# A change to a kernel

A Trainium2 kernel in raw Bass. Each change is traced through the code before it is run; then its result is given, and at the end why.

## The inputs

From the reference program:

~~~python
D_MODEL = 1024
BATCH = 1
SEQ = 256
DEPTH = 2
HEAD_DIM = 64
MOBA_HEADS = 8
MOBA_BLOCK = 256
MOBA_TOPK = 3
MOBA_Q_CHUNK = 32
FOX_HEADS = 8
FOX_Q_BLOCK = 128
POOL_WINDOWS = (2, 4, 8, 16)
POOL_GROUP = 128
POOL_WIDTH = POOL_GROUP * len(POOL_WINDOWS)
MEM_HEADS = 4
MEM_HEAD_DIM = 128
MEM_LEN = 256
ROPE_THETA = 500000.0
ROT_DIM = HEAD_DIM // 4
N_BRANCH = 4
BRANCH_WIDTH = 512
D_FF = 2816
RMS_EPS = 1e-6
NEG_INF = -1e30
MOBA_WIDTH = MOBA_HEADS * HEAD_DIM
FOX_WIDTH = FOX_HEADS * HEAD_DIM
MEM_WIDTH = MEM_HEADS * MEM_HEAD_DIM
IN_SIZES = (3 * MOBA_WIDTH, 3 * FOX_WIDTH, FOX_HEADS, POOL_WIDTH, MEM_WIDTH, N_BRANCH * D_MODEL)
IN_SPLITS = tuple(sum(IN_SIZES[:i + 1]) for i in range(len(IN_SIZES) - 1))
D_IN = sum(IN_SIZES)
kernel_name = 'hybrid_moba_pool_fox_memory_macaron'
_drawn_inputs = setup_inputs
def setup_inputs(seed: int = 0) -> dict:
    key = jax.random.key(seed)
    ks = jax.random.split(key, 26)
    f32 = jnp.float32
    def dense(k, shape, fan_in):
        return jax.random.normal(k, shape, f32) * (fan_in ** -0.5)
    def gain(k, shape):
        return 1.0 + 0.05 * jax.random.normal(k, shape, f32)
    x = jax.random.normal(ks[0], (BATCH, SEQ, D_MODEL), f32)
    mem = jax.random.normal(ks[1], (BATCH, MEM_LEN, D_MODEL), f32)
    offsets = jax.random.randint(ks[2], (BATCH, 1), 0, 1024, dtype=jnp.int32)
    positions = offsets + jnp.arange(SEQ, dtype=jnp.int32)[None, :]
    L = DEPTH
    return {
        'x': x,
        'mem': mem,
        'positions': positions,
        'norm_ffn1': gain(ks[3], (L, D_MODEL)),
        'w_ffn1_in': dense(ks[4], (L, D_MODEL, 2 * D_FF), D_MODEL),
        'w_ffn1_out': dense(ks[5], (L, D_FF, D_MODEL), D_FF),
        'norm_mix': gain(ks[6], (L, D_MODEL)),
        'w_in': dense(ks[7], (L, D_MODEL, D_IN), D_MODEL),
        'b_forget': jax.random.uniform(ks[8], (L, FOX_HEADS), f32, 1.0, 5.0),
        'moba_q_gain': gain(ks[9], (L, HEAD_DIM)),
        'moba_k_gain': gain(ks[10], (L, HEAD_DIM)),
        'fox_q_gain': gain(ks[11], (L, HEAD_DIM)),
        'fox_k_gain': gain(ks[12], (L, HEAD_DIM)),
        'norm_mem': gain(ks[13], (L, D_MODEL)),
        'w_mem_kv': dense(ks[14], (L, D_MODEL, 2 * MEM_WIDTH), D_MODEL),
        'mem_q_gain': gain(ks[15], (L, MEM_HEAD_DIM)),
        'mem_k_gain': gain(ks[16], (L, MEM_HEAD_DIM)),
        'pool_mix': dense(ks[17], (L, len(POOL_WINDOWS), POOL_GROUP, POOL_GROUP), POOL_GROUP),
        'pool_scale': gain(ks[18], (L, POOL_WIDTH)),
        'w_branch': dense(ks[19], (L, N_BRANCH, BRANCH_WIDTH, D_MODEL), BRANCH_WIDTH),
        'w_out': dense(ks[20], (L, D_MODEL, D_MODEL), D_MODEL),
        'norm_ffn2': gain(ks[21], (L, D_MODEL)),
        'w_ffn2_in': dense(ks[22], (L, D_MODEL, 2 * D_FF), D_MODEL),
        'w_ffn2_out': dense(ks[23], (L, D_FF, D_MODEL), D_FF),
    }
def setup_inputs(seed=0):
    import zlib
    import numpy as np
    out = dict(_drawn_inputs(seed))
    spreads = {}
    factors = {'moba_q_gain': 8.0,
     'moba_k_gain': 8.0,
     'fox_q_gain': 5.616,
     'fox_k_gain': 6.667,
     'norm_mem': 8.0,
     'mem_q_gain': 8.0,
     'mem_k_gain': 8.0}
    for name, (base, spread) in spreads.items():
        noise = np.random.default_rng([zlib.crc32(name.encode()), seed]).standard_normal(out[name].shape)
        drawn = base * np.exp(spread * noise) if base else spread * noise
        out[name] = __import__('jax').numpy.asarray(drawn.astype(out[name].dtype))
    for name, factor in factors.items():
        out[name] = (out[name] * factor).astype(out[name].dtype)
    return out
~~~

## The kernel

This version passes the check below. Parts that the changes do not touch are left out, as marked.

~~~python
from contextlib import ExitStack
import numpy as np
import concourse.bass as bass
from concourse import mybir
F32 = mybir.dt.float32
F32R = mybir.dt.float32r
I32 = mybir.dt.int32
ACT = mybir.ActivationFunctionType
ALU = mybir.AluOpType
AX = mybir.AxisListType
P = 128
DEPTH, SEQ, DM, DFF = 2, 256, 1024, 2816
NT = SEQ // P
KC = DM // P
FC = DFF // P
HD, NH = 64, 8
MHD, MH = 128, 4
BW, BC = 512, 4
EPS = 1e-6
# ... lines 20 to 27 left out
FFN_STEPS = FC + FC // 2
TOP = 2
FFN1_0 = TOP
MIX0 = FFN1_0 + FFN_STEPS
MIX = []
TOP_MIX = [("mk", None, -1, 0), ("mk", None, -1, 1)]
def _blocks():
    b = 1
    def proj(kind, arg=None):
        nonlocal b
        MIX.append((kind, arg, b, 0))
        MIX.append((kind, arg, b, 1))
        b += 1
# ... lines 41 to 49 stand in the diff
    for dh in range(2):
        MIX.append(("y", (1, dh), b + 1 + dh, 0))
    b += 3
    for n in (0, 2, 3):
        for dh in range(2):
            proj("gate", (n, dh))
# ... lines 56 to 59 left out
    return b
N_BLOCKS = _blocks()
FFN2_0 = MIX0 + len(MIX)
# ... lines 63 to 76 stand in the diff
for s, task in [
    (_step_of("mv"), ("norm", None)),
# ... lines 79 to 91 stand in the diff
    (_step_of("gate", (0, 0), 1), ("oT", 1)),
    (_step_of("y", (0, 0)), ("qkT", 2)),
    (_step_of("gate", (0, 1)), ("scores", 4)),
    (_step_of("y", (0, 1)), ("probsT", 4)),
    (_step_of("gate", (2, 0)), ("values", 4)), (_step_of("gate", (2, 0)), ("scores", 5)),
    (_step_of("y", (2, 0)), ("probsT", 5)),
    (_step_of("gate", (2, 1)), ("values", 5)),
    (_step_of("y", (2, 1)), ("oT", 2)),
    (_step_of("gate", (3, 1)), ("zT", 0)),
    (_step_of("out", 0), ("zT", 1)),
# ... lines 102 to 107 stand in the diff
        self.sem, self.per_layer, self.credit = sem, per_layer, credit
    def at(self, layer, count):
        return layer * self.per_layer + (self.credit + count)
def build(nc, x_d, mem_d, w1i_d, w1o_d, win_d, wkv_d, pmix_d, wbr_d, wout_d, w2i_d, w2o_d,
          gains_d, pos_d, const_d, freq_d, out_d):
    ctx = ExitStack()
    with ctx:
        def sb(name, shape, dt=F32, scope=ctx):
            return scope.enter_context(nc.sbuf_tensor(name, shape, dt))
# ... lines 117 to 134 left out
        ss = sb("ss", [P, NT, 2])
        ms = sb("ms", [P, 16])
        rs = sb("rs", [P, 16])
        ra = sb("ra", [P, 16])
        rb = sb("rb", [P, 16])
        hss = sb("hss", [P, 16])
        mx = sb("mx", [P, 8])
        nmx = sb("nmx", [P, 8])
        den = sb("den", [P, 8])
        rden = sb("rden", [P, 8])
        fz = sb("fz", [P, NT, NH])
        fna = sb("fna", [P, NT, NH])
        fe = sb("fe", [P, NT, NH])
        fl = sb("fl", [P, NT, NH])
        lf = sb("lf", [P, NT, NH])
        negc = sb("negc", [NH, SEQ])
        x = sb("x", [P, NT, DM])
        memN = sb("memN", [P, KC, SEQ])
# ... lines 153 to 161 left out
        mem_n = qk[:, :, :, :].rearrange("p a t c -> p a (t c)")
        vals = sb("vals", [P, 3, NT, BW])
        qkT_buf = sb("qkT", [P, 2, 2, BC, SEQ])
# ... lines 165 to 169 left out
        gate = sb("gate", [P, 2, NT, BW])
        xn = gate[:, :, :, :].rearrange("p a t c -> p a (t c)")
        with ExitStack() as early:
            memx = sb("memx", [P, NT, DM], F32, early)
        brT = [[sb(f"brT{i}_{part}", [P, BC, SEQ], F32R) for part in ("hi", "lo")] for i in range(2)]
# ... lines 175 to 177 left out
        z = sb("z", [P, NT, DM])
        rot = z[:, 1, 0:4 * NT * NH * 8].rearrange("p (i t h d) -> p i t h d", i=4, t=NT, h=NH)
        bank = [ctx.enter_context(nc.psum_tensor(f"bank{i}", [P, 512], F32)) for i in range(8)]
        def tally(name, per_layer, credit=0):
            return Tally(ctx.enter_context(nc.semaphore(name)), per_layer, credit)
        setup_loads = ctx.enter_context(nc.semaphore("setup_loads"))
        x_loaded = ctx.enter_context(nc.semaphore("x_loaded"))
        setup_step = ctx.enter_context(nc.semaphore("setup_step"))
        stored = ctx.enter_context(nc.semaphore("stored"))
# ... lines 187 to 190 left out
        mem_loaded = [ctx.enter_context(nc.semaphore(f"mem_loaded{t}")) for t in range(NT)]
        ident_loaded = ctx.enter_context(nc.semaphore("ident_loaded"))
        gains_loaded = ctx.enter_context(nc.semaphore("gains_loaded"))
        mem_squares = ctx.enter_context(nc.semaphore("mem_squares"))
# ... lines 195 to 201 stand in the diff
        ang_ready = tally("ang_ready", 2)
        trig_done = tally("trig_done", 2)
        own_ready = tally("own_ready", 1)
        x_ready = tally("x_ready", 12, 1)
        sumsq = tally("sumsq", 12)
# ... lines 207 to 215 left out
        taken_act = tally("taken_act", sum(k in BY_ACT for k in BLOCK_KIND.values()))
        taken_dve = tally("taken_dve", sum(k not in BY_ACT for k in BLOCK_KIND.values()))
# ... lines 218 to 240 left out
        def unit_words(step, k):
            local = step - (FFN1_0 if step < MIX0 else FFN2_0)
            if (step < MIX0 or step >= FFN2_0) and 0 <= local < FC:
                i, half = divmod(local, 2)
# ... lines 245 to 266 left out
        def _(sp):
            for t in range(NT):
                sp.dma_start(memx[:, t, :], mem_d[0, t * P:(t + 1) * P, :]).then_inc(mem_loaded[t], 16)
            sp.dma_start(x[:, :, :], x_d[0].rearrange("(t p) d -> p t d", p=P)).then_inc(x_loaded, 16)
# ... lines 271 to 295 left out
            with sp.Fori(0, DEPTH) as L:
                for i, (kind, arg, b, half) in enumerate(TOP_MIX + MIX):
# ... lines 298 to 319 left out
                    else:
                        at = {"qa": 0, "ka": BW, "va": 2 * BW, "qc": 3 * BW, "kc": 4 * BW, "vc": 5 * BW,
                              "pu": IN_POOL, "qm": IN_MEMQ}.get(kind)
                        if kind == "gate":
                            at = IN_GATE + arg[0] * DM + arg[1] * BW
# ... lines 325 to 333 left out
        def _(pe):
# ... lines 335 to 342 left out
            def norm_transposes(L, index, banks, by_tile, tiles=(0, 1)):
                for t in tiles:
                    for kc in range(KC):
                        if t == 0 and not by_tile and kc == 0:
                            pe.wait_ge(xn_ready.sem, xn_ready.at(L, 4 * index + 4))
                        if by_tile and kc % 4 == 0:
                            pe.wait_ge(xn_ready.sem, xn_ready.at(L, 4 * index + 2 * t + kc // 4 + 1))
# ... lines 350 to 353 left out
            def hidden(L, base, first_chunk, norm):
                def body(j, c):
                    n = 2 * (base + c)
# ... lines 357 to 363 stand in the diff
                        for kc in range(KC):
                            if c == 0 and k == 0 and kc % 2 == 0:
                                pe.wait_ge(h_ready.sem, h_ready.at(L, 4 * norm + kc // 2 + 1))
# ... lines 367 to 370 left out
            def rows(L, steps, acts, first, last, before_end=None):
                units = [(step, k) for step in steps for k in range(2)]
                def product(t, u):
# ... lines 374 to 376 left out
                    for (ap, wp) in ((0, 0), (0, 1), (1, 0)):
                        for half in range(2):
                            mm = pe.matmul(bank[4 + 2 * t + half][:, :], a[ap], w[wp][:, half * 512:(half + 1) * 512],
# ... lines 380 to 404 left out
            def heads(L, g):
                br = g // 2
                buf = qkT_buf[:, br % 2]
                odd = g % 2
                hs = [(2 * c + odd, c, HD * odd) for c in range(BC)] if br < 2 else [(h, h, 0) for h in (2 * odd, 2 * odd + 1)]
                return br, buf, hs
            def task(L, stage, arg):
# ... lines 412 to 418 stand in the diff
                    if arg == 2:
                        pe.wait_ge(split_lo.sem, split_lo.at(L, 2 * SPLITS.index("o1") + 2))
# ... lines 421 to 427 left out
                elif stage == "scores":
                    br, buf, hs = heads(L, arg)
                    pe.wait_ge(qT_ready.sem, qT_ready.at(L, br + 1))
                    pe.wait_ge(kT_ready.sem, kT_ready.at(L, br + 1))
# ... lines 432 to 434 left out
                    if arg == 3:
                        pe.wait_ge(split_lo.sem, split_lo.at(L, 2 * SPLITS.index("mixed") + 2))
                    for i, (h, c, p) in enumerate(hs):
                        q, k = buf[p:p + (HD if br < 2 else MHD), 0, c, :], buf[p:p + (HD if br < 2 else MHD), 1, c, :]
                        if br < 2:
# ... lines 440 to 443 left out
                        for out, t, keys in outs:
                            mm = pe.matmul(out, q[:, t * P:(t + 1) * P], k[:, 0:keys], start=True, stop=br != 1)
                            if br == 1:
                                mm = pe.matmul(out, ident[0:NH, h:h + 1].to_broadcast([NH, P]), negc[:, 0:keys], start=False, stop=True)
                    mm.then_inc(scores_ready.sem, 1)
                elif stage == "probsT":
                    br, buf, hs = heads(L, arg)
                    pe.wait_ge(probs_ready.sem, probs_ready.at(L, arg + 1))
                    for i in range(len(hs)):
                        if br < 2:
# ... lines 454 to 460 left out
                    mm.then_inc(pT_ps.sem, 1)
                elif stage == "values":
# ... lines 463 to 469 stand in the diff
                        pe.wait_ge(fna_ready.sem, fna_ready.at(L, 1))
                    if arg == 4:
                        pe.wait_ge(kT_ready.sem, kT_ready.at(L, 3))
                    for i, (h, c, p) in enumerate(hs):
                        if br < 2:
                            for t in range(NT):
                                out = bank[7][:, t * SEQ + i * HD:t * SEQ + (i + 1) * HD]
                                for kt in range(t + 1):
                                    mm = pe.matmul(out, pT[:, t + kt, i * P:(i + 1) * P], vals[:, br, kt, h * HD:(h + 1) * HD],
# ... lines 479 to 486 left out
                elif stage == "cumsum":
                    pe.wait_ge(lf_ready.sem, lf_ready.at(L, 1))
                    pe.wait_ge(pT_act.sem, pT_act.at(L, 2))
# ... lines 490 to 496 stand in the diff
                        out = bank[4 + g // 2][:, (g % 2) * SEQ:(g % 2 + 1) * SEQ]
                        pe.matmul(out, qk[:, 1, 0, g * P:(g + 1) * P], band[:, g, 0:SEQ], start=True, stop=False)
# ... lines 499 to 502 left out
                elif stage in ("oT", "zT"):
                    if stage == "oT":
# ... lines 505 to 509 left out
                            pe.wait_ge(pT_dve.sem, pT_dve.at(L, 4))
                        if arg == 2:
# ... lines 512 to 518 stand in the diff
                            pe.wait_ge(split_lo.sem, split_lo.at(L, 2 * SPLITS.index("o2") + 2))
                    for c in range(BC):
                        for t in range(NT):
# ... lines 522 to 525 left out
            def dense(L, s, kind, arg, b, half):
                    if b is not None and b >= 3 and half == 0:
                        by_act, count = taken_before(b - 2)
                        sig = taken_act if by_act else taken_dve
                        pe.wait_ge(sig.sem, sig.at(L, count))
                    if kind == "y":
                        pe.wait_ge(split_lo.sem, split_lo.at(L, 2 * SPLITS.index({0: "o0", 1: "mixed", 2: "o1", 3: "o2"}[arg[0]]) + 2))
                        acts = brT[{1: 0, 0: 1, 2: 0, 3: 1}[arg[0]]]
                    elif kind in ("mk", "mv"):
# ... lines 535 to 549 left out
                    elif kind == "mixing":
                        pe.wait_ge(split_lo.sem, split_lo.at(L, 2 * SPLITS.index("pooled") + 2))
# ... lines 552 to 560 left out
                    elif kind == "out":
                        if arg % 2 == 0:
                            pe.wait_ge(split_lo.sem, split_lo.at(L, 2 * SPLITS.index("z0" if arg == 0 else "z1") + 2))
# ... lines 564 to 568 left out
                    else:
                        nk = BC if kind == "y" else KC
                        for k in range(2):
                            wait_unit(L, 2 * s + k)
                            w = [unit_slot(part, s, k).rearrange("p (k c) -> p k c", k=2) for part in range(2)]
                            for kk in range(2):
                                kc = 4 * half + 2 * k + kk
                                if kind == "mk" and kc % 2 == 0:
# ... lines 577 to 583 left out
            def mixer(L):
                for i, (kind, arg, b, half) in enumerate(MIX):
                    dense(L, MIX0 + i, kind, arg, b, half)
                    for stage, targ in TASKS.get(MIX0 + i, ()):
# ... lines 588 to 590 left out
            for t in range(NT):
                pe.wait_ge(mem_rows, t + 1)
                for kc in range(KC):
                    at = (kc % 2) * SEQ + t * P
# ... lines 595 to 601 stand in the diff
                norm_transposes(L, 0, 4, True)
                dense(L, 1, "mk", None, -1, 1)
                feed_forward(L, 0, FFN1_0)
# ... lines 605 to 611 left out
        HEAD_DST = {"mk": (kmem, MH), "qa": (qk[:, 0], NH), "ka": (qk[:, 1], NH), "qc": (qk[:, 0], NH),
                    "kc": (qk[:, 1], NH), "qm": (qk[:, 0], MH)}
        GATES = [arg for kind, arg, _, _ in MIX if kind == "y"]
        def banks_of(s):
            b = TOP_MIX[s][2] if s < TOP else MIX[s - MIX0][2]
# ... lines 617 to 620 left out
        def _(act):
# ... lines 622 to 628 left out
            def norm(L, index, t, ready):
                for half in range(2):
                    if L is not None:
                        act.wait_ge(x_ready.sem, x_ready.at(L, ready if index == 0 else ready + 2 * t + half + 1))
                    at = slice(half * 512, (half + 1) * 512)
                    act.activation(xn[:, t, at], x[:, t, at], ACT.Square, accum_out=ss[:, t, half:half + 1]).then_inc(sumsq.sem, 1)
            def norm_hi(L, index, banks):
                if index == 0:
                    act.wait_ge(own_ready.sem, own_ready.at(L, 1))
                for b in range(4):
                    act.wait_ge(xnT.sem, xnT.at(L, 4 * index + b + 1))
# ... lines 640 to 673 left out
            def feed_forward(L, which, base):
# ... lines 675 to 687 left out
                else:
                    norm(L, 3, 0, 8)
            def split(L, name):
                dst, first, factor = split_target(name)
                at = 2 * PS_ORDER.index(name)
# ... lines 693 to 696 left out
            def task(L, stage, arg):
                if stage == "norm":
                    norm_hi(L, 1, 4)
                elif stage == "qkT":
# ... lines 701 to 706 left out
                elif stage == "scores":
                    act.wait_ge(max_ready.sem, max_ready.at(L, arg + 1))
                    if arg < 4:
                        for i in range(4):
                            for t in range(NT):
                                p = probs[:, i * P:(i + 1) * P] if t == 0 else probs[:, 512 + i * SEQ:512 + (i + 1) * SEQ]
                                last = act.activation(p, p, ACT.Exp, bias=nmx[:, 4 * t + i:4 * t + i + 1], scale=HD ** -0.5,
                                                      accum_out=den[:, 4 * t + i:4 * t + i + 1])
                    else:
                        act.wait_ge(pT_ps.sem, pT_ps.at(L, arg))
                        for i in range(2):
                            for t in range(NT):
                                last = act.activation(probs[:, t * 512 + i * SEQ:t * 512 + (i + 1) * SEQ],
                                                      bank[4 + t][:, i * SEQ:(i + 1) * SEQ], ACT.Exp,
                                                      bias=nmx[:, 2 * t + i:2 * t + i + 1], scale=MHD ** -0.5,
                                                      accum_out=den[:, 2 * t + i:2 * t + i + 1])
                    last.then_inc(probs_ready.sem, 1)
                elif stage == "probsT":
                    act.wait_ge(pT_ps.sem, pT_ps.at(L, arg + 1))
                    act.activation(pT[:, 0, :], bank[4][:, :], ACT.Copy).then_inc(pT_act.sem, 1)
                elif stage == "pool":
# ... lines 728 to 732 left out
            def serve(L, s, kind, arg, half):
                if kind == "f":
                    act.wait_ge(fna_ready.sem, fna_ready.at(L, 1))
                    act.activation(fe[:, :, :], fna[:, :, :], ACT.Exp).then_inc(fe_done.sem, 1)
                    act.wait_ge(fe_done.sem, fe_done.at(L, 1))
                    act.activation(fl[:, :, :], fe[:, :, :], ACT.Ln, bias=1.0).then_inc(fl_done.sem, 1)
                elif kind == "mixing":
                    for b in range(2):
                        act.wait_ge(used.sem, used.at(L, 2 * s + b + 1))
                        for g in (2 * b, 2 * b + 1):
                            last = act.activation(brT[0][0][:, g, :], bank[6 + b][:, (g % 2) * SEQ:(g % 2 + 1) * SEQ], ACT.Copy,
                                                  scale=gain(POOL_AT + g))
                        last.then_inc(split_hi.sem, 1)
                elif half == 1 and kind != "out":
                    act.wait_ge(used.sem, used.at(L, 2 * s + 2))
                    banks = banks_of(s)
# ... lines 749 to 755 stand in the diff
                    elif kind in BY_ACT:
                        if kind == "pu":
                            act.wait_ge(qkT_ps.sem, qkT_ps.at(L, 2))
                        dst = qk[:, 1] if kind == "pu" else vals[:, {"va": 0, "vc": 1, "mv": 2}[kind]]
                        for t in range(NT):
                            last = act.activation(dst[:, t, :], banks[t][:, :], ACT.Copy)
                        last.then_inc(taken_act.sem, 1)
                    else:
                        if kind in ("qc", "kc", "qm"):
                            act.wait_ge(qkT_ps.sem, qkT_ps.at(L, 2 if kind == "qm" else 1))
                        dst, heads = HEAD_DST[kind]
                        for t in range(NT):
                            act.activation(dst[:, t, :], banks[t][:, :], ACT.Square).then_inc(squares.sem, 1)
            def mixer(L):
                for i, (kind, arg, b, half) in enumerate(MIX):
                    if (kind, arg) == ("out", 2):
                        break
                    ahead(L, MIX0 + i)
                    serve(L, MIX0 + i, kind, arg, half)
                    for stage, targ in TASKS.get(MIX0 + i, ()):
# ... lines 776 to 779 left out
            act.dma_start(const[:, P:], const_d[:, P:]).then_inc(setup_loads, 16)
            act.dma_start(freq[:, :], freq_d).then_inc(setup_loads, 16)
            act.dma_start(pos_i[:, :], pos_d).then_inc(setup_loads, 16)
# ... lines 783 to 797 stand in the diff
                norm(L, 0, 1, 0)
                for k in range(2):
# ... lines 800 to 803 left out
                serve(L, 1, "mk", None, 1)
# ... lines 805 to 809 left out
        def _(dve):
            links, setups = [0], [0]
            def link(L, ins):
                if L is None:
                    setups[0] += 1
                    ins.then_inc(setup_step, 1)
                    dve.wait_ge(setup_step, setups[0])
                else:
                    links[0] += 1
                    ins.then_inc(vlink.sem, 1)
                    dve.wait_ge(vlink.sem, vlink.at(L, links[0]))
            def lo(L, step, k, j=None):
                done = hi_done.at(L, 2 * step + k + 1)
                dve.wait_ge(hi_done.sem, done if j is None else done + 8 * j)
                _, view, _ = unit_words(step, k)
                dve.tensor_tensor(unit_out(1, step, k), view, unit_out(0, step, k).bitcast(F32), ALU.subtract)\
                    .then_inc(lo_done.sem, 1)
            def newton(L, r, m, n):
                link(L, dve.tensor_scalar(r.bitcast(I32), m.bitcast(I32), -0.5, 1597463007.0, ALU.mult, ALU.add))
# ... lines 829 to 838 left out
            def norm(L, index, t):
                layer = 0 if L is None else L
                dve.wait_ge(sumsq.sem, sumsq.at(layer, 4 * index + 2 * t + 1))
                link(L, dve.tensor_scalar(ms[:, 0:1], ss[:, t, 0:1], 0.5 / DM, 0.5 * EPS, ALU.mult, ALU.add))
                dve.wait_ge(sumsq.sem, sumsq.at(layer, 4 * index + 2 * t + 2))
                link(L, dve.scalar_tensor_tensor(ms[:, 0:1], ss[:, t, 1:2], 0.5 / DM, ms[:, 0:1], ALU.mult, ALU.add))
                newton_row(L)
                for half in range(2):
                    at = slice(half * 512, (half + 1) * 512)
                    dve.tensor_scalar(xn[:, t, at], x[:, t, at], rs[:, 0:1], -1.0, ALU.mult, ALU.mult).then_inc(xn_ready.sem, 1)
            def norm_lo(L, index, banks):
                for b in range(4):
                    dve.wait_ge(h_hi.sem, h_hi.at(L, 4 * index + b + 1))
                    for kc in (2 * b, 2 * b + 1):
                        last = dve.scalar_tensor_tensor(hT[1][:, kc, :], bank[banks + b][:, (kc % 2) * SEQ:(kc % 2 + 1) * SEQ],
                                                        gain(NORM_AT + index * KC + kc), hT[0][:, kc, :].bitcast(F32),
                                                        ALU.mult, ALU.subtract)
                    last.then_inc(h_ready.sem, 1)
            def memory_lo(L, count):
                for kc in range(KC):
                    if kc % 2 == 0:
                        dve.wait_ge(memh_hi.sem, memh_hi.at(L, 4 * (count - 1) + kc // 2 + 1))
                    last = dve.scalar_tensor_tensor(memhT[1][:, kc, :], memN[:, kc, :], next_gain[:, 0, kc:kc + 1],
                                                    memhT[0][:, kc, :].bitcast(F32), ALU.mult, ALU.subtract)
                    if kc % 2:
                        last.then_inc(memh_ready.sem, 1)
            def hidden(L, base, first_chunk):
                def body(j, c):
# ... lines 867 to 869 left out
                    lo(L, s + 2, 0, j)
                    dve.wait_ge(silu_done.sem, plus(silu_done.at(L, first_chunk + c + 1), 4))
                    dve.tensor_tensor(prod[:, c % 2, :], silu[:, c % 2, :], bank[c % 4][:, SEQ:2 * SEQ], ALU.mult)\
                        .then_inc(prod_done.sem, 1)
                    lo(L, s + 2, 1, j)
# ... lines 875 to 879 left out
            def ahead(L, s):
                if s + 2 < STEPS:
                    lo(L, s + 2, 0)
                    lo(L, s + 2, 1)
            def add_rows(L, phase, t, last_step, factor):
# ... lines 885 to 888 left out
                for half in range(2):
                    xs = x[:, t, half * 512:(half + 1) * 512]
                    dve.scalar_tensor_tensor(xs, bank[4 + 2 * t + half][:, :], factor, xs, ALU.mult, ALU.add)\
                        .then_inc(x_ready.sem, 1)
            def boundary(L, phase, index, s, factor):
# ... lines 894 to 903 stand in the diff
                for t in range(NT):
                    last = dve.tensor_scalar(ang[:, t, :], freq[:, :], pos_f[:, t:t + 1], None, ALU.mult)
                link(L, last)
                link(L, dve.tensor_scalar(turns[:, :, :], ang[:, :, :], float(1 / (2 * np.pi)), 12582912.0, ALU.mult, ALU.add))
                link(L, dve.tensor_scalar(turns[:, :, :], turns[:, :, :], 12582912.0, None, ALU.subtract))
                for part in TWO_PI_PARTS:
                    link(L, dve.scalar_tensor_tensor(ang[:, :, :], turns[:, :, :], -part, ang[:, :, :], ALU.mult, ALU.add))
                dve.tensor_scalar(ang[:, :, :], ang[:, :, :], 3.1415925, -3.1415925, ALU.min, ALU.max).then_inc(ang_ready.sem, 1)
                dve.wait_ge(trig_done.sem, trig_done.at(L, 1))
                dve.tensor_scalar(turns[:, :, :], absang[:, :, :], -1.0, float(np.pi / 2), ALU.mult, ALU.add).then_inc(ang_ready.sem, 1)
            def feed_forward(L, which, base):
                steps_in_loop(dve, base, hidden(L, base, which * FC))
                last_two = base + FFN_STEPS - 2
                for r in range(FC // 2 - 2):
# ... lines 918 to 920 left out
                    if which == 1 and r == 2:
                        dve.tensor_copy(next_gain[:, :, :], gains[:, bass.ds(L + 1, 1), MEMORY_AT:MEMORY_AT + KC])\
                            .then_inc(next_gain_ready.sem, 1)
                        memory_lo(L, 2)
                if which == 0:
                    boundary(L, 0, 1, last_two, 0.5)
                else:
                    add_rows(L, 2, 0, last_two + 1, 0.5)
                    norm(L, 3, 0)
                    add_rows(L, 2, 1, last_two + 1, 0.5)
            def split(L, name):
                dst, first, factor = split_target(name)
                at = 2 * SPLITS.index(name)
                for b in range(2):
                    dve.wait_ge(split_hi.sem, split_hi.at(L, at + b + 1))
                    chunks = slice(2 * b, 2 * b + 2)
                    dve.scalar_tensor_tensor(dst[1][:, chunks, :], bank[first + b][:, :].rearrange("p (c t) -> p c t", c=2), factor,
                                             dst[0][:, chunks, :].bitcast(F32), ALU.mult, ALU.subtract).then_inc(split_lo.sem, 1)
            def bc(ap, shape):
                return ap.to_broadcast(shape)
            def task(L, stage, arg):
                if stage == "norm":
                    norm_lo(L, 1, 4)
                elif stage == "qkT":
                    dve.wait_ge(qkT_ps.sem, qkT_ps.at(L, arg + 1))
                    for b in range(2):
                        last = dve.tensor_scalar(qkT_buf[:, arg % 2, 1, 2 * b:2 * b + 2, :],
                                                 bank[6 + b][:, :].rearrange("p (c t) -> p c t", c=2),
                                                 1.0 if arg == 0 else gain(HEAD_AT + 2 * (arg - 1) + 1), None, ALU.mult)
                    last.then_inc(kT_ready.sem, 1)
                elif stage == "scores":
                    dve.wait_ge(scores_ready.sem, scores_ready.at(L, arg + 1))
                    if arg < 4:
                        if arg:
                            dve.wait_ge(pT_ps.sem, pT_ps.at(L, arg))
                        dve.tensor_tensor(probs[:, 0:512].rearrange("p (h k) -> p h k", h=4),
                                          bank[4][:, :].rearrange("p (h k) -> p h k", h=4),
                                          mask[:, None, P:SEQ].to_broadcast([P, 4, P]), ALU.add)
                        for b in range(2):
                            at = 512 + 512 * b
                            last = dve.tensor_tensor(probs[:, at:at + 512].rearrange("p (h k) -> p h k", h=2),
                                                     bank[5 + b][:, :].rearrange("p (h k) -> p h k", h=2),
                                                     mask[:, None, :].to_broadcast([P, 2, SEQ]), ALU.add)
                        link(L, last)
                        dve.tensor_reduce(mx[:, 0:4], probs[:, 0:512].rearrange("p (h k) -> p h k", h=4), axis=AX.X, op=ALU.max)
                        link(L, dve.tensor_reduce(mx[:, 4:8], probs[:, 512:].rearrange("p (h k) -> p h k", h=4), axis=AX.X, op=ALU.max))
                        dve.tensor_scalar(nmx[:, :], mx[:, :], -(HD ** -0.5), None, ALU.mult).then_inc(max_ready.sem, 1)
                    else:
# ... lines 969 to 971 left out
                        link(L, last)
                        dve.tensor_scalar(nmx[:, 0:4], mx[:, 0:4], -(MHD ** -0.5), None, ALU.mult).then_inc(max_ready.sem, 1)
                elif stage == "probsT":
                    dve.wait_ge(pT_ps.sem, pT_ps.at(L, arg + 1))
                    for b in range(2 if arg < 4 else 1):
                        last = dve.tensor_copy(pT[:, 1 + b, :], bank[5 + b][:, :])
                    last.then_inc(pT_dve.sem, 1)
                elif stage == "values":
                    br, n, d = arg // 2, 4 if arg < 4 else 2, HD if arg < 4 else MHD
                    dve.wait_ge(pv_ready.sem, pv_ready.at(L, arg + 1))
                    link(L, dve.reciprocal(rden[:, 0:2 * n], den[:, 0:2 * n]))
                    if arg < 4:
                        dst = o[:, br].rearrange("p t (h two d) -> p t h two d", two=2, d=d)[:, :, :, arg % 2, :]
                    else:
                        dst = o[:, br].rearrange("p t (two h d) -> p t two h d", two=2, d=d)[:, :, arg % 2]
                    dve.tensor_tensor(dst,
                                      bank[7][:, :].rearrange("p (t h d) -> p t h d", t=NT, h=n),
                                      rden[:, 0:2 * n].rearrange("p (t h) -> p t h", t=NT)[:, :, :, None].to_broadcast([P, NT, n, d]),
                                      ALU.mult).then_inc(o_ready.sem, 1)
                elif stage == "cumsum":
                    dve.wait_ge(c_ready.sem, c_ready.at(L, 1))
                    dve.tensor_scalar(negc[:, :], bank[4][0:NH, 0:SEQ], -float(HD ** 0.5), None, ALU.mult).then_inc(negc_ready.sem, 1)
# ... lines 994 to 999 left out
            def serve(L, s, kind, arg, half):
                if kind == "f":
                    dve.wait_ge(used.sem, used.at(L, 2 * s + 2))
                    link(L, dve.tensor_tensor(fz[:, :, :], bank[7][:, 0:NT * NH].rearrange("p (t h) -> p t h", t=NT),
                                              own[:, :, FORGET_AT:FORGET_AT + NH].to_broadcast([P, NT, NH]), ALU.add))
                    dve.scalar_tensor_tensor(fna[:, :, :], fz[:, :, :], -1.0, fz[:, :, :], ALU.mult, ALU.min).then_inc(fna_ready.sem, 1)
                    dve.wait_ge(fl_done.sem, fl_done.at(L, 1))
                    dve.scalar_tensor_tensor(lf[:, :, :], fz[:, :, :], 0.0, fl[:, :, :], ALU.min, ALU.subtract).then_inc(lf_ready.sem, 1)
                elif kind == "mixing":
                    at = 2 * SPLITS.index("mixed")
                    for b in range(2):
                        dve.wait_ge(split_hi.sem, split_hi.at(L, at + b + 1))
                        for g in (2 * b, 2 * b + 1):
                            last = dve.scalar_tensor_tensor(brT[0][1][:, g, :], bank[6 + b][:, (g % 2) * SEQ:(g % 2 + 1) * SEQ],
                                                            gain(POOL_AT + g), brT[0][0][:, g, :].bitcast(F32),
                                                            ALU.mult, ALU.subtract)
                        last.then_inc(split_lo.sem, 1)
# ... lines 1017 to 1023 stand in the diff
                    gs = [gate[:, idx % 2, t, :] for t in range(NT)]
                    for t in range(NT):
                        last = dve.scalar_tensor_tensor(zs[t] if idx < 2 else gs[t], gs[t], 1.0, banks[t][:, :], ALU.add, ALU.mult)
                    if idx >= 2:
                        link(L, last)
                        for t in range(NT):
                            last = dve.tensor_tensor(zs[t], zs[t], gs[t], ALU.add)
                    last.then_inc(taken_dve.sem, 1)
                elif half == 1 and kind in NORMED:
# ... lines 1033 to 1035 left out
                    dve.wait_ge(squares.sem, squares.at(L, 2 * NORMED.index(kind) + 2))
                    link(L, dve.tensor_reduce(hss[:, 0:NT * heads].rearrange("p (t h) -> p t h", t=NT),
                                              dst[:, :, :].rearrange("p t (h d) -> p t h d", h=heads), axis=AX.X, op=ALU.add))
                    n = NT * heads
                    link(L, dve.tensor_scalar(ms[:, 0:n], hss[:, 0:n], 1.0 / d, EPS, ALU.mult, ALU.add))
                    newton(L, rs[:, 0:n], ms[:, 0:n], n)
                    for t in range(NT):
                        last = dve.tensor_tensor(dst[:, t, :].rearrange("p (h d) -> p h d", h=heads),
                                                 banks[t][:, :].rearrange("p (h d) -> p h d", h=heads),
                                                 rs[:, t * heads:(t + 1) * heads, None].to_broadcast([P, heads, d]), ALU.mult)
                    if kind in ("qa", "ka"):
                        link(L, last)
                        at = MOBA_AT + (0 if kind == "qa" else HD)
                        for t in range(NT):
                            rows = dst[:, t, :].rearrange("p (h d) -> p h d", h=heads)
                            last = dve.tensor_tensor(rows, rows, own[:, :, at:at + HD].to_broadcast([P, heads, HD]), ALU.mult)
                        link(L, last)
# ... lines 1053 to 1055 left out
                        for i, (a, b) in enumerate(((0, 0), (1, 1), (1, 0), (0, 1))):
                            last = dve.tensor_tensor(rot[:, i], halves[a], tables[b], ALU.mult)
                        link(L, last)
                        dve.tensor_tensor(halves[0], rot[:, 0], rot[:, 1], ALU.subtract)
                        last = dve.tensor_tensor(halves[1], rot[:, 2], rot[:, 3], ALU.add)
                    last.then_inc(taken_dve.sem, 1)
            def mixer(L):
                for i, (kind, arg, b, half) in enumerate(MIX):
# ... lines 1064 to 1072 stand in the diff
            for t in range(NT):
                dve.wait_ge(mem_squares, t + 1)
                link(None, dve.tensor_scalar(ms[:, 0:1], ss[:, t, 0:1], 0.5 / DM, 0.5 * EPS, ALU.mult, ALU.add))
                newton_row(None)
# ... lines 1077 to 1089 stand in the diff
                for k in range(2):
                    lo(L, 0, k)
                dve.tensor_copy(own[:, :, :], gains[:, bass.ds(L, 1), :]).then_inc(own_ready.sem, 1)
                norm(L, 0, 1)
                for k in range(2):
                    lo(L, 1, k)
                dve.wait_ge(own_ready.sem, own_ready.at(L, 1))
                norm_lo(L, 0, 4)
                ahead(L, 0)
                ahead(L, 1)
# ... lines 1100 to 1106 stand in the diff
_rest = 2 * np.pi
for _bits in (9, 11, 24):
# ... lines 1109 to 1125 left out
def shape_constants():
# ... lines 1127 to 1136 left out
    half = HD // 8
    freq = np.power(np.float32(500000.0), -np.arange(half, dtype=np.float32) * np.float32(2.0 / (2 * half))).astype(np.float32)
# ... lines 1139 to 1146 left out
        args.append(nc.dram_tensor(name, a.shape, mybir.dt.from_np(a.dtype), kind="ExternalInput").ap())
# ... lines 1148 to 1158 left out
~~~

## The check

Each version is built for the chip and then run in the instruction-level simulator with its race detector on. The run must end, and the outputs must be finite and agree with the reference within bounds. A version can fail by a data race, a semaphore race, a deadlock, NaN or inf, wrong values, a read of memory that it has not written, or a refusal by the build. The simulator fills memory that was never written with NaN and refuses most reads of bytes that still belong to an earlier tile.

## Change 1, to the kernel above

~~~diff
--- before.py
+++ after.py
@@ -41,9 +41,9 @@
     for kind in ("mv", "qa", "ka", "va", "qc", "kc", "vc"):
         proj(kind)
     MIX.append(("f", None, None, 0))
-    for kind in ("qm", "pu"):
-        proj(kind)
     proj("gate", (1, 0))
+    proj("pu")
+    proj("qm")
     MIX.append(("gate", (1, 1), b, 0))
     MIX.append(("mixing", None, None, 0))
     MIX.append(("gate", (1, 1), b, 1))
@@ -63,14 +63,17 @@
 STEPS = FFN2_0 + FFN_STEPS
 UNITS = 2 * STEPS
 assert STEPS % RAW == 0 and UNITS % SLOTS == 0
-BLOCK_KIND = {}
+BLOCK_KIND, BLOCK_OF = {}, {}
 for kind, arg, b, half in TOP_MIX + MIX:
     if b is not None:
         BLOCK_KIND[b] = kind
+        BLOCK_OF[kind, arg] = b
 BY_ACT = ("mv", "va", "vc", "pu", "gate")
 def taken_before(b):
     by_act = BLOCK_KIND[b] in BY_ACT
     return by_act, sum((kind in BY_ACT) == by_act for i, kind in BLOCK_KIND.items() if i <= b)
+def release(kind, arg=None):
+    return taken_before(BLOCK_OF[kind, arg])[1]
 def _step_of(kind, arg=None, half=0):
     return MIX0 + next(i for i, s in enumerate(MIX) if s[0] == kind and s[1] == arg and s[3] == half)
 TASKS = {}
@@ -79,13 +82,14 @@
     (_step_of("va", None, 1), ("qkT", 0)),
     (_step_of("qc"), ("scores", 0)),
     (_step_of("kc"), ("probsT", 0)),
-    (_step_of("kc", None, 1), ("values", 0)), (_step_of("kc", None, 1), ("scores", 1)),
+    (_step_of("kc", None, 1), ("scores", 1)),
+    (_step_of("vc"), ("values", 0)),
     (_step_of("vc", None, 1), ("probsT", 1)),
-    (_step_of("qm"), ("values", 1)), (_step_of("qm"), ("cumsum", None)),
-    (_step_of("qm", None, 1), ("qkT", 1)),
-    (_step_of("pu"), ("scores", 2)),
-    (_step_of("gate", (1, 0)), ("probsT", 2)),
-    (_step_of("gate", (1, 0), 1), ("values", 2)), (_step_of("gate", (1, 0), 1), ("pool", None)),
+    (_step_of("gate", (1, 0)), ("values", 1)), (_step_of("gate", (1, 0)), ("cumsum", None)),
+    (_step_of("gate", (1, 0), 1), ("qkT", 1)),
+    (_step_of("pu", None, 1), ("scores", 2)),
+    (_step_of("qm"), ("probsT", 2)),
+    (_step_of("qm", None, 1), ("values", 2)), (_step_of("qm", None, 1), ("pool", None)),
     (_step_of("gate", (1, 1), 1), ("scores", 3)),
     (_step_of("y", (1, 1)), ("probsT", 3)),
     (_step_of("gate", (0, 0)), ("values", 3)), (_step_of("gate", (0, 0)), ("oT", 0)),
@@ -102,6 +106,7 @@
 ]:
     TASKS.setdefault(s, []).append(task)
 SPLITS = ["pooled", "mixed", "o0", "o1", "o2", "z0", "z1"]
+LATER = ("qc", "kc", "qm")
 NORMED = ["mk", "qa", "ka", "qc", "kc", "qm"]
 class Tally:
     def __init__(self, sem, per_layer, credit=0):
@@ -195,7 +200,6 @@
         mem_rows = ctx.enter_context(nc.semaphore("mem_rows"))
         mem_turned = ctx.enter_context(nc.semaphore("mem_turned"))
         memN_act = ctx.enter_context(nc.semaphore("memN_act"))
-        memN_dve = ctx.enter_context(nc.semaphore("memN_dve"))
         next_gain_ready = tally("next_gain_ready", 1)
         memh_hi = tally("memh_hi", 4)
         memh_ready = tally("memh_ready", 4)
@@ -357,7 +361,7 @@
                     need = prod_done.at(L, first_chunk + c + 1 - 4)
                     pe.wait_ge(prod_done.sem, need if j is None else need + 4 * j)
                     if c == 2 and norm == 0:
-                        pe.wait_ge(taken_dve.sem, taken_dve.at(L, 1))
+                        pe.wait_ge(taken_dve.sem, taken_dve.at(L, release("mk")))
                     for k in range(2):
                         wait_unit(L, n + k, j)
                         w = [unit_slot(part, base + c, k).rearrange("p (k c) -> p k c", k=KC) for part in range(2)]
@@ -412,7 +416,7 @@
                 if stage == "norm":
                     norm_transposes(L, 1, 4, False)
                 elif stage == "qkT":
-                    pe.wait_ge(taken_dve.sem, taken_dve.at(L, {0: 3, 1: 5, 2: 6}[arg]))
+                    pe.wait_ge(taken_dve.sem, taken_dve.at(L, release({0: "ka", 1: "kc", 2: "qm"}[arg])))
                     if arg == 1:
                         pe.wait_ge(o_ready.sem, o_ready.at(L, 2))
                         pe.wait_ge(negc_ready.sem, negc_ready.at(L, 1))
@@ -463,7 +467,7 @@
                     br, buf, hs = heads(L, arg)
                     pe.wait_ge(pT_act.sem, pT_act.at(L, arg + 1))
                     pe.wait_ge(pT_dve.sem, pT_dve.at(L, arg + 1))
-                    pe.wait_ge(taken_act.sem, taken_act.at(L, {0: 2, 1: 3, 2: 1}[br]))
+                    pe.wait_ge(taken_act.sem, taken_act.at(L, release({0: "va", 1: "vc", 2: "mv"}[br])))
                     if arg:
                         pe.wait_ge(o_ready.sem, o_ready.at(L, arg))
                     if arg == 1:
@@ -490,7 +494,7 @@
                     pe.matmul(bank[4][0:NH, 0:SEQ], lf[:, 0, :], upto, start=True, stop=False)
                     pe.matmul(bank[4][0:NH, P:SEQ], lf[:, 1, :], upto[:, 0:P], start=False, stop=True).then_inc(c_ready.sem, 1)
                 elif stage == "pool":
-                    pe.wait_ge(taken_act.sem, taken_act.at(L, 4))
+                    pe.wait_ge(taken_act.sem, taken_act.at(L, release("pu")))
                     pe.wait_ge(pT_act.sem, pT_act.at(L, 3))
                     pe.wait_ge(pT_dve.sem, pT_dve.at(L, 3))
                     for g in range(4):
@@ -512,7 +516,7 @@
                             pe.wait_ge(pT_act.sem, pT_act.at(L, 6))
                             pe.wait_ge(pT_dve.sem, pT_dve.at(L, 6))
                     else:
-                        pe.wait_ge(taken_dve.sem, taken_dve.at(L, 13 + arg))
+                        pe.wait_ge(taken_dve.sem, taken_dve.at(L, release("y", (3, arg))))
                         first = 4 if arg == 0 else 0
                         src = z[:, :, arg * BW:(arg + 1) * BW]
                         if arg == 0:
@@ -595,7 +599,6 @@
                     mm = pe.transpose(bank[kc // 2][:, at:at + P], mem_n[:, t, kc * P:(kc + 1) * P], ident)
             mm.then_inc(mem_turned, 1)
             pe.wait_ge(memN_act, 1)
-            pe.wait_ge(memN_dve, 1)
             pe.wait_ge(setup_loads, 16 * N_SETUP)
             with pe.Fori(0, DEPTH) as L:
                 dense(L, 0, "mk", None, -1, 0)
@@ -749,7 +752,7 @@
                     if kind == "gate":
                         idx = GATES.index(arg)
                         if idx >= 2:
-                            act.wait_ge(taken_dve.sem, taken_dve.at(L, 6 + idx - 1))
+                            act.wait_ge(taken_dve.sem, taken_dve.at(L, release("y", GATES[idx - 2])))
                         for t in range(NT):
                             last = act.activation(gate[:, idx % 2, t, :], banks[t][:, :], ACT.Tanh, scale=0.5)
                         last.then_inc(taken_act.sem, 1)
@@ -783,15 +786,14 @@
             for t in range(NT):
                 act.wait_ge(mem_loaded[t], 16)
                 act.activation(mem_n[:, t, :], memx[:, t, :], ACT.Square, accum_out=ss[:, t, 0:1]).then_inc(mem_squares, 1)
+            act.wait_ge(x_loaded, 16)
+            norm(None, 0, 0, 0)
             act.wait_ge(mem_turned, 1)
-            for b in range(2):
+            for b in range(4):
                 last = act.activation(memN[:, 2 * b:2 * b + 2, :], bank[b][:, :].rearrange("p (c t) -> p c t", c=2), ACT.Copy)
             last.then_inc(memN_act, 1)
             act.wait_ge(memN_act, 1)
-            act.wait_ge(memN_dve, 1)
             memory_hi(0, 1)
-            act.wait_ge(x_loaded, 16)
-            norm(None, 0, 0, 0)
             with act.Fori(0, DEPTH) as L:
                 for k in range(2):
                     hi(L, 0, k)
@@ -894,10 +896,15 @@
                 add_rows(L, phase, 0, s + 1, factor)
                 norm(L, index, 0)
                 lo(L, s + 2, 0)
-                lo(L, s + 2, 1)
+                if index == 2:
+                    lo(L, s + 2, 1)
                 add_rows(L, phase, 1, s + 1, factor)
+                if index == 1:
+                    lo(L, s + 2, 1)
+                norm(L, index, 1)
                 lo(L, s + 3, 0)
-                norm(L, index, 1)
+                if index == 2:
+                    norm_lo(L, 2, 0)
                 lo(L, s + 3, 1)
             def angles(L):
                 link(L, dve.tensor_copy(pos_f[:, :], pos_i[:, :]))
@@ -1017,7 +1024,7 @@
                 elif kind == "y":
                     n, dh = arg
                     idx = GATES.index(arg)
-                    dve.wait_ge(taken_act.sem, taken_act.at(L, 4 + idx + 1))
+                    dve.wait_ge(taken_act.sem, taken_act.at(L, release("gate", arg)))
                     dve.wait_ge(used.sem, used.at(L, 2 * s + 2))
                     banks = banks_of(s)
                     zs = [z[:, t, dh * BW:(dh + 1) * BW] for t in range(NT)]
@@ -1064,9 +1071,13 @@
                     if (kind, arg) == ("out", 2):
                         break
                     ahead(L, MIX0 + i)
-                    serve(L, MIX0 + i, kind, arg, half)
+                    later = kind in LATER
+                    if not later:
+                        serve(L, MIX0 + i, kind, arg, half)
                     for stage, targ in TASKS.get(MIX0 + i, ()):
                         task(L, stage, targ)
+                    if later:
+                        serve(L, MIX0 + i, kind, arg, half)
                 boundary(L, 1, 2, FFN2_0 - 2, 1.0)
             dve.sem_inc(lo_done.sem, lo_done.credit)
             dve.sem_inc(prod_done.sem, prod_done.credit)
@@ -1077,13 +1088,9 @@
                 dve.tensor_scalar(mem_n[:, t, :], memx[:, t, :], rs[:, 0:1], -1.0, ALU.mult, ALU.mult).then_inc(mem_rows, 1)
             dve.wait_ge(gains_loaded, 16)
             dve.tensor_copy(next_gain[:, :, :], gains[:, 0:1, MEMORY_AT:MEMORY_AT + KC]).then_inc(next_gain_ready.sem, 1)
-            dve.wait_ge(mem_turned, 1)
-            for b in range(2, 4):
-                last = dve.tensor_copy(memN[:, 2 * b:2 * b + 2, :], bank[b][:, :].rearrange("p (c t) -> p c t", c=2))
-            last.then_inc(memN_dve, 1)
-            memory_lo(0, 1)
             dve.wait_ge(x_loaded, 16)
             norm(None, 0, 0)
+            memory_lo(0, 1)
             dve.sem_inc(x_ready.sem, x_ready.credit)
             dve.wait_ge(setup_loads, 16 * N_SETUP)
             with dve.Fori(0, DEPTH) as L:
@@ -1100,7 +1107,6 @@
                 serve(L, 1, "mk", None, 1)
                 feed_forward(L, 0, FFN1_0)
                 mixer(L)
-                norm_lo(L, 2, 0)
                 feed_forward(L, 1, FFN2_0)
             assert links[0] == VLINKS, links
 TWO_PI_PARTS = []
~~~

### Trace

1. Hunks in order.
   - `_blocks`: after `f` the order becomes gate (1,0), pu, qm. Blocks 8, 9, 10 hold these in place of qm, pu, gate.
   - `BLOCK_OF` and `release`: counts are derived from block numbers.
   - `TASKS`: scores 1 stays at kc half 1, values 0 moves to vc half 0, and the later stages shift to gate (1,0), pu and qm.
   - `LATER`: DVE serves qc, kc and qm after the step's tasks.
   - Semaphore `memN_dve` is dropped, with its PE and ACT waits.
   - `taken_act` and `taken_dve` constants become `release(...)` on PE, ACT and DVE.
   - ACT setup: `norm(None, 0, 0, 0)` moves ahead of `mem_turned`, and ACT copies banks 0 to 3 into `memN`.
   - DVE `boundary`: `lo` calls are reordered, and `norm_lo(L, 2, 0)` moves into it from the layer body.
   - DVE setup: the `memN` copy is removed, and `memory_lo(0, 1)` follows `norm(None, 0, 0)`.

2. Counts. DVE takes mk 1, qa 2, ka 3, qc 4, kc 5, qm 6, y(1,0) 7. So `release("kc")` is 5 and `release("qm")` is 6, as the old table had. The y blocks follow in `GATES` order, so y(3,arg) gives 13+arg. ACT takes mv 1, va 2, vc 3, gate(1,0) 4, pu 5, gate(1,1) 6. The old pool constant of 4 becomes 5, and `4 + idx + 1` for idx 0 becomes 4. ACT serves in `MIX` order, gate before pu, so both match.

3. Could the new order deadlock? PE at gate(1,0), block 8, waits for block 6, kc, DVE count 5. DVE serves kc after task scores 1. That task needs `scores_ready` 2, issued by PE at kc half 1, and `pT_ps` 1 from kc half 0. The squares for kc come from ACT's serve, which precedes its scores task. PE at y(1,0), block 12, waits for qm, served by DVE after values 2 and pool, whose PE parts precede it. No cycle appears in the printed waits.

4. PSUM banks 4 to 6 with scores 1 ahead of values 0. Previously the values stage, with `pe.wait_ge(pT_act.sem, pT_act.at(L, arg + 1))` and its `pT_dve` twin, stood before scores 1. Now scores 1 may write bank 4 while ACT still copies probsT 0 from it, unless its own waits cover that. Lines 432 to 434 of that stage are left out, so this stays open and carries no weight.

5. `den` with the same move. ACT scores 1 waits `max_ready` 2, then writes `accum_out=den[:, 4 * t + i:...]`, all eight columns. DVE issues `max_ready` 2 at kc half 1, and only at vc half 0 runs `dve.reciprocal(rden[:, 0:2 * n], den[:, 0:2 * n])` for values 0. Does anything hold ACT until values 0 has read group 0's sums? ACT's scores branch has no `o_ready` wait, and `den` has one copy. Group 0 can therefore be divided by group 1's sums. Whether DVE's `ahead` at vc, which waits `hi_done`, orders the ACT write before the read depends on ACT's unseen `ahead`. The result is either a race or a wrong normalisation.

6. Setup, `memN`. ACT waits `mem_turned`, which follows all PE transposes, copies four banks, increments `memN_act`, waits on it and then runs `memory_hi(0, 1)`. DVE's `memory_lo` waits `memh_hi`, raised by ACT afterwards, so `memN` is written before its read. PE's `memN_act` wait now covers ACT's release of banks 0 to 3. The dropped semaphore leaves no hole here.

7. Setup, the moved norm. What else did `act.wait_ge(mem_turned, 1)` order before it? ACT first runs, for t = 0 and 1, `act.activation(mem_n[:, t, :], memx[:, t, :], ACT.Square, accum_out=ss[:, t, 0:1]).then_inc(mem_squares, 1)`. It then waits only `x_loaded` 16 and runs `norm(None, 0, 0, 0)`. With `L` None the `x_ready` wait is skipped, and for half 0 the instruction writes `accum_out=ss[:, t, half:half + 1]`, which is `ss[:, 0, 0:1]`.

8. The reader of that column. DVE runs `dve.wait_ge(mem_squares, t + 1)`, then `dve.tensor_scalar(ms[:, 0:1], ss[:, t, 0:1], ...)`. At t = 0 this reads `ss[:, 0, 0:1]`, the same four bytes per partition. Formerly ACT stood behind `mem_turned`. PE raises that after `mem_rows`, which DVE increments after reading `ss`, so the chain closed.

9. Does any remaining wait order the read before the new write? `mem_loaded` and `x_loaded` come from SP's three DMAs, whose printed lines carry no wait on DVE. ACT waits neither `mem_rows` nor `setup_step` before the norm. DVE's wait on `mem_squares` orders only the first ACT write before the read. The engines run separate instruction streams, synchronised only by semaphores, as the Trainium skill's architecture overview states. So nothing orders this write after the read. Column `ss[:, 1, 0:1]` at t = 1 is not touched, since the norm takes tile 0 only.

10. The other product of that norm: `xn` is the `gate` buffer, apart from `mem_n` in `qk`. DVE's `norm(None, 0, 0)` waits `sumsq` 1 and 2, so its own read of `ss` has a producer. Its `ms` and `rs` uses follow the memory loop on DVE.

11. `boundary`: index 2 places `norm_lo(L, 2, 0)` after `norm(L, index, 1)`, which is the producer of the last `xn_ready`. Its `h_hi` waits depend on PE transposes and ACT, neither shown to need the following `lo(L, s + 3, 1)` first. ACT's boundary lines are left out, so that part goes no further.

12. Weighing. The `ss` overwrite is met first, in setup, on printed lines alone, and is unordered on every schedule. The `den` fault comes later and would give wrong values if it were reached. The forecast is a data race on `ss[:, 0, 0:1]` between ACT's early norm and DVE's memory-norm read.

Verdict before the run: it fails with a data race (chance of passing: 4 in 100).

### Result

The version failed with a data race.

~~~text
RaceCondition: Single-core race (core 0)
WRITE(ss) without proper synchronization with prior op READ(ss) which is DVE instruction #1, but this WRITE is only synchronized with DVE instructions through #0.
Prior Instruction I-5828 : DVE TensorScalarPtr wait:S[mem_squares]>=1 out=[dt.float32@ms_set:[[16, 128], [1, 1]]] in=[dt.float32@ss_set:[[4, 128], [1, 1]], 0.00048828125, 0.0000005] op0=AluOpType.mult reverse0=False op1=AluOpType.add reverse1=False apply_transpose=False is_tensor_scalar_addr=False is_scalar_tensor_tensor=False is_tensor_tensor_scan=False negate_second_output=False  update:S[setup_step]++1
Current Instruction I-4381 : ACT Activation wait:S[x_loaded]>=16 out=[dt.float32@gate_set:[[2048, 128], [1, 512]], dt.float32@ss_set:[[4, 128], [1, 1]]] in=[dt.float32@x_set:[[2048, 128], [1, 512]], 0, 1, 0] func=ActivationFunctionType.Square  update:S[sumsq]++1
~~~

## Trying a fix

Steps 7 to 9 found it: READ(ss) is DVE #1, I-5828; WRITE(ss) is ACT I-4381, after `x_loaded`>=16 only, ordered through DVE #0. ACT must await that read's `setup_step` increment. Step 5's `den` needs two copies; step 4's banks and bank 7 likely need PE waits.

~~~diff
--- before.py
+++ after.py
@@ -146,6 +146,5 @@
         mx = sb("mx", [P, 8])
         nmx = sb("nmx", [P, 8])
-        den = sb("den", [P, 8])
-        rden = sb("rden", [P, 8])
+        den = [sb("den", [P, 8]), sb("rden", [P, 8])]
         fz = sb("fz", [P, NT, NH])
         fna = sb("fna", [P, NT, NH])
@@ -439,4 +438,7 @@
                     if arg == 3:
                         pe.wait_ge(split_lo.sem, split_lo.at(L, 2 * SPLITS.index("mixed") + 2))
+                    if arg == 1:
+                        pe.wait_ge(pT_act.sem, pT_act.at(L, 1))
+                        pe.wait_ge(pT_dve.sem, pT_dve.at(L, 1))
                     for i, (h, c, p) in enumerate(hs):
                         q, k = buf[p:p + (HD if br < 2 else MHD), 0, c, :], buf[p:p + (HD if br < 2 else MHD), 1, c, :]
@@ -454,4 +456,6 @@
                     br, buf, hs = heads(L, arg)
                     pe.wait_ge(probs_ready.sem, probs_ready.at(L, arg + 1))
+                    if arg == 1:
+                        pe.wait_ge(o_ready.sem, o_ready.at(L, 1))
                     for i in range(len(hs)):
                         if br < 2:
@@ -715,5 +719,5 @@
                                 p = probs[:, i * P:(i + 1) * P] if t == 0 else probs[:, 512 + i * SEQ:512 + (i + 1) * SEQ]
                                 last = act.activation(p, p, ACT.Exp, bias=nmx[:, 4 * t + i:4 * t + i + 1], scale=HD ** -0.5,
-                                                      accum_out=den[:, 4 * t + i:4 * t + i + 1])
+                                                      accum_out=den[arg % 2][:, 4 * t + i:4 * t + i + 1])
                     else:
                         act.wait_ge(pT_ps.sem, pT_ps.at(L, arg))
@@ -723,5 +727,5 @@
                                                       bank[4 + t][:, i * SEQ:(i + 1) * SEQ], ACT.Exp,
                                                       bias=nmx[:, 2 * t + i:2 * t + i + 1], scale=MHD ** -0.5,
-                                                      accum_out=den[:, 2 * t + i:2 * t + i + 1])
+                                                      accum_out=den[arg % 2][:, 2 * t + i:2 * t + i + 1])
                     last.then_inc(probs_ready.sem, 1)
                 elif stage == "probsT":
@@ -788,4 +792,5 @@
                 act.activation(mem_n[:, t, :], memx[:, t, :], ACT.Square, accum_out=ss[:, t, 0:1]).then_inc(mem_squares, 1)
             act.wait_ge(x_loaded, 16)
+            act.wait_ge(setup_step, 1)
             norm(None, 0, 0, 0)
             act.wait_ge(mem_turned, 1)
@@ -987,5 +992,6 @@
                     br, n, d = arg // 2, 4 if arg < 4 else 2, HD if arg < 4 else MHD
                     dve.wait_ge(pv_ready.sem, pv_ready.at(L, arg + 1))
-                    link(L, dve.reciprocal(rden[:, 0:2 * n], den[:, 0:2 * n]))
+                    sums = den[arg % 2]
+                    link(L, dve.reciprocal(sums[:, 0:2 * n], sums[:, 0:2 * n]))
                     if arg < 4:
                         dst = o[:, br].rearrange("p t (h two d) -> p t h two d", two=2, d=d)[:, :, :, arg % 2, :]
@@ -994,5 +1000,5 @@
                     dve.tensor_tensor(dst,
                                       bank[7][:, :].rearrange("p (t h d) -> p t h d", t=NT, h=n),
-                                      rden[:, 0:2 * n].rearrange("p (t h) -> p t h", t=NT)[:, :, :, None].to_broadcast([P, NT, n, d]),
+                                      sums[:, 0:2 * n].rearrange("p (t h) -> p t h", t=NT)[:, :, :, None].to_broadcast([P, NT, n, d]),
                                       ALU.mult).then_inc(o_ready.sem, 1)
                 elif stage == "cumsum":
~~~

The first `setup_step` increment comes from the very read that the message names, so ACT's write now follows it. Group parity separates the sums of groups 0 and 1 in the storage of `den` and `rden`; the in-place reciprocal keeps the link count and the space. The added PE waits name work issued earlier, so a deadlock is unlikely. The left-out `ahead` and boundary lines on ACT and PE remain the main risk. Chance of passing: 77 in 100.

The patched version passed the check.

The pass confirms that the message's race is gone: ACT now waits for the very read of `ss`, and the norm stays ahead of `mem_turned`, giving up only its overlap with that read. The three added PE waits were not tested alone. The waits, for banks 4 to 6 and bank 7, guess at left-out lines and may add order already there. The patched version was not run on a chip.

## Why change 1 failed

The deciding rule is the architecture page's: engines run independently, and only semaphores order them. Before the change, `mem_turned` protected the column: PE raises it only after its `mem_rows` waits, and DVE raises `mem_rows` after reading the sums. With that chain gone, a chip could normalise the first tile of memory with a sum of squares over half the columns of `x`. The loads in between do not order the write after the read (not run).

The trace in hindsight. The forecast was right, and steps 7 to 9 decided it: same column, the lost `mem_turned` chain, and no substitute wait. The counts in step 2 recompute: `release("kc")` is 5, `release("pu")` is 5, and the counts for y(3,arg) are 13 and 14.

Step 4 and the `ahead` part of step 5 rested on left-out lines, as did the `boundary` part of step 11. The patched version keeps the new `boundary` order and the early scores 1, and the simulator shows no race or deadlock there. Since it also adds waits and splits `den`, its pass does not settle steps 4 and 5 for the failing version. The single `den` of step 5 was not reached by the failing run, and no run tested it alone.

To carry over. When an instruction moves ahead of a semaphore wait, list every buffer it reads or writes, accumulator outputs included. Where another engine also accesses the same bytes and at least one of the two writes them, check whether that wait alone ordered the two; if so, add another wait or give the two separate storage, as the patch does for `den`.
